# A change to a kernel

A Trainium2 kernel in raw Bass. Each change is traced through the code before it is run; then its result is given, and at the end why.

## The inputs

From the reference program:

~~~python
D_MODEL = 1024
BATCH = 1
SEQ = 128
DEPTH = 2
DEC_BATCH = 1
DEC_SEQ = 256
PAST_LEN = 128
F32 = jnp.float32
NEG = -1e30
GRID_W = 64
HEAD_DIM = 64
SCALE = HEAD_DIM ** -0.5
ROPE_BASE = 10000.0
EPS = 1e-6
HG_HEADS = 4
HG_DK = 64
HG_DV = 64
HG_W = HG_HEADS * HG_DK
HG_CHUNK = 16
WIN_HEADS = 6
WIN_KV = 2
WIN = 128
POOL_GROUPS = 4
POOL_GC = 64
POOL_W = POOL_GROUPS * POOL_GC
POOL_SIZES = (2, 4, 8, 16)
NA_HEADS = 4
NA_KH = 8
NA_KW = 16
NA_QW = 16
NA_SPAN = NA_QW + NA_KW
QBLK = 128
N_BRANCH = 4
BRANCH_W = (HG_W, WIN_HEADS * HEAD_DIM, POOL_W, NA_HEADS * HEAD_DIM)
MIX_W = sum(BRANCH_W)
IN_SIZES = (HG_W, HG_W, HG_W, HG_W, HG_W,
            WIN_HEADS * HEAD_DIM, WIN_KV * HEAD_DIM, WIN_KV * HEAD_DIM,
            POOL_W,
            NA_HEADS * HEAD_DIM, NA_HEADS * HEAD_DIM, NA_HEADS * HEAD_DIM)
IN_COLS = sum(IN_SIZES)
N_EXPERTS = 32
TOP_K = 4
D_EXPERT = 256
D_SHARED = 256
ROUTED_SCALE = 2.5
MOE_BLK = 128
~~~

The reference program's inputs, by name, type and shape:

~~~text
x_prompt: float32 [1, 128, 1024]
x_sample: float32 [1, 256, 1024]
cache_win_k: float32 [1, 2, 128, 2, 64]
cache_win_v: float32 [1, 2, 128, 2, 64]
cache_na_k: float32 [1, 2, 128, 4, 64]
cache_na_v: float32 [1, 2, 128, 4, 64]
state_hgrn: float32 [1, 2, 2, 4, 64, 64]
c: float32 [1, 1024]
c_ctx: float32 [1024]
w_mod: float32 [2, 1024, 6144]
b_mod: float32 [2, 6144]
norm1_g: float32 [2, 1024]
norm2_g: float32 [2, 1024]
w_in: float32 [2, 1024, 2944]
w_mgate: float32 [2, 1024, 4096]
b_mgate: float32 [2, 4096]
hg_lb: float32 [2, 2, 256]
hg_onorm: float32 [2, 64]
win_qn: float32 [2, 64]
win_kn: float32 [2, 64]
win_sink: float32 [2, 6]
pool_w: float32 [2, 4, 64, 64]
pool_scale: float32 [2, 256]
na_qn: float32 [2, 64]
na_kn: float32 [2, 64]
na_rpb: float32 [2, 4, 15, 31]
w_branch: float32 [2, 1152, 1024]
w_out: float32 [2, 1024, 1024]
w_router: float32 [2, 1024, 32]
b_router: float32 [2, 32]
w_eg: float32 [2, 32, 1024, 256]
w_eu: float32 [2, 32, 1024, 256]
w_ed: float32 [2, 32, 256, 1024]
w_sg: float32 [2, 1024, 256]
w_su: float32 [2, 1024, 256]
w_sd: float32 [2, 256, 1024]
~~~

## The kernel

This version passes the check below. Parts that the changes do not touch are left out, as marked.

~~~python
import concourse.bass as bass
from concourse import mybir
from contextlib import ExitStack
import itertools
F32 = mybir.dt.float32
ALU = mybir.AluOpType
ACT = mybir.ActivationFunctionType
AX = mybir.AxisListType
P = 128
D = 1024
KC = D // P
T = 384
# ... lines 13 to 28 left out
DSLOT = 2 * D
HB = P // 2
# ... lines 31 to 33 left out
NBANK = 4
# ... lines 35 to 54 left out
class Cursor:
    def __init__(self, order):
        self.order, self.at = order, 0
    def next(self):
        i = self.order[self.at]
        self.at = (self.at + 1) % len(self.order)
        return i
    def restart(self, order=None):
        self.at = 0
        if order is not None:
# ... lines 65 to 71 stand in the diff
    for q, kind in enumerate(PAIR_KINDS):
        if kind == "f":
            jobs.append((full, (2 * q, 2 * q + 1)))
            unit_of[full] = 2 * q
            full += 1
        else:
            for h in range(2):
                jobs.append((half, (2 * q + h,)))
                unit_of[half] = 2 * q + h
                half += 1
    assert full == FULL - 1 and half == NE
    unit_of[FULL - 1] = 2 * len(PAIR_KINDS)
    return jobs, unit_of
JOBS, UNIT_OF = expert_plan()
NPAIR = len(PAIR_KINDS)
NSTAT = 2 * NPAIR
NU = NSTAT + 2 * (1 + EXTRA)
NUX = NU + 2
LOOP_PAIR = 9
DEEP = 5
# ... lines 92 to 99 stand in the diff
    return (1 + x + (x >= LOOP_JOB)) % 4
def loop_slot(l):
    return JOB_SLOTS[l][LOOP_JOB % NSLOT]
LOOP_DOWN = (1 + LOOP_JOB) % 4
# ... lines 104 to 119 left out
def attention_fill(l):
# ... lines 121 to 123 left out
    for part in plan:
        step = []
        for x in part:
            step.append(("mod", i) if x == "m" else ("unit", int(x, 16)))
            i += x == "m"
        steps.append(step)
    assert i == len(ATT_MODS[l])
    return steps
def slot_plan():
    free, slots, jobs = list(range(NSLOT)), [], []
    for l in range(DEPTH):
        order, held = [], {}
        def take(name):
            held[name] = free.pop(0)
            order.append(held[name])
        def give(name):
            free.append(held.pop(name))
# ... lines 141 to 163 left out
        slots.append(order)
        jobs.append(free + [held["shared"]])
# ... lines 166 to 182 left out
def build(nc, A, O):
    ctx = ExitStack()
    with ctx:
        def sb(name, shape):
            return ctx.enter_context(nc.sbuf_tensor(name, shape, F32))
        def sem(name):
            return ctx.enter_context(nc.semaphore(name))
# ... lines 190 to 230 left out
        def ib(name, shape, dt):
            return ctx.enter_context(nc.sbuf_tensor(name, shape, dt))
# ... lines 233 to 248 left out
        h2_d = nc.dram_tensor("h2_rows", [T, D], F32, kind="Internal").ap()
        sum_d = [nc.dram_tensor(f"expert_sums{b}", [2 * T, D // 2], F32, kind="Internal").ap() for b in range(2)]
        arena = sb("arena", [P, 11520])
# ... lines 252 to 267 left out
        S = ar(2, SROW, HD)
# ... lines 269 to 298 left out
        ups = [ar(P), ar(P)]
        aa = [ar(P), ar(P)]
        aT = [ar(P), ar(P)]
        hN = ar(NT, D)
# ... lines 303 to 308 stand in the diff
        above, at_rank, rank_unit = (rank_tiles[:, NE * k:NE * k + NE] for k in range(3))
        rank_rows = rank_tiles[:, 3 * NE:5 * NE]
        key_of, rank_of, cap_of, unit_of_rank = (small[0:NE, 56 + k:57 + k] for k in range(4))
        warmed = small[:, 62:63]
        merged_flat = merged[:, :, :].rearrange("p a b -> p (a b)")
        eq = merged_flat[:, 0:NT * TOPK * NE]
        extra_after = merged_flat[0:1, 0:EXTRA * NE].rearrange("p (a b) -> p a b", b=NE)
        XL = merged_flat[:, 4 * T:4 * T + D]
        row_hot = arena[:, used[0] - DSLOT - D:used[0] - DSLOT][:, 0:NT * TOPK * HB].rearrange("p (a b) -> p a b", b=HB)
        unit_hot, unit_token, unit_weight = (x[:, 0:NT * TOPK * NUX].rearrange("p (a b) -> p a b", b=NUX) for x in
                                             (XT[0].rearrange("p a b -> p (a b)"), XT[1].rearrange("p a b -> p (a b)"), XL))
        nat_flat = nat[:, :, :].rearrange("p a b -> p (a b)")
        dslots = [nat_flat[:, 0:DSLOT], nat_flat[:, DSLOT:2 * DSLOT], dslot_arena,
                  hT[:, :, :].rearrange("p a b -> p (a b)")[:, 0:DSLOT]]
        acc_flat = yT[:, 0:8, :].rearrange("p a b -> p (a b)")
        acc = acc_flat.rearrange("p (t n) -> p t n", n=D)
        acc_second = merged_flat.rearrange("p (t n) -> p t n", n=D)
# ... lines 326 to 329 left out
        Ysh = acc_flat.rearrange("p (t n) -> p t n", n=D // 2)
        vb = [ctx.enter_context(nc.psum_tensor(f"vb{i}", [P, 512], F32)) for i in range(NBANK)]
        ab = [ctx.enter_context(nc.psum_tensor(f"ab{i}", [P, 512], F32)) for i in range(NBANK)]
# ... lines 333 to 337 left out
        vfull = [sem(f"vfull{i}") for i in range(NBANK)]
        vfree = [sem(f"vfree{i}") for i in range(NBANK)]
        afull = [sem(f"afull{i}") for i in range(NBANK)]
        afree = [sem(f"afree{i}") for i in range(NBANK)]
# ... lines 342 to 395 left out
        gb_ready = sem("gb_ready")
        gb_free = sem("gb_free")
        merged_ready = sem("merged_ready")
        sc_ready = sem("sc_ready")
        hid_full = [sem("hid_full0"), sem("hid_full1")]
        si_ready = sem("si_ready")
        a_ready = sem("a_ready")
        at_ready = sem("at_ready")
        acc_ready = sem("acc_ready")
        chosen_ready = sem("chosen_ready")
        logits_ready = sem("logits_evacuated")
        rank_hot_ready, rank_rows_ready = sem("ranks_one_hot_ready"), sem("units_and_capacities_ready")
        h2_stored = sem("h2_stored")
        entries_ready = sem("entries_ready")
# ... lines 410 to 413 left out
        dfreed = [sem(f"down_slot_freed{i}") for i in range(4)]
# ... lines 415 to 421 left out
        shared_full = [sem(f"shared_rows_full{i}") for i in range(2)]
        shared_ready = sem("shared_ready")
        shared_stored = sem("shared_stored")
        rows_out = [sem(f"rows_gathered{i}") for i in range(DEEP)]
# ... lines 426 to 439 left out
        def head_scales(eng, ops, k):
# ... lines 441 to 445 left out
            eng.drain()
# ... lines 447 to 454 left out
        def _(sp):
            cur = Cursor(SLOTS[0])
            def load(parts, s=None):
                s = cur.next() if s is None else s
# ... lines 459 to 465 left out
            for l in range(DEPTH):
# ... lines 467 to 483 left out
                def branch_and_gate(p, u):
                    two, nb = PASSES[p], u // 4
                    if u % 8 == 0:
                        def rows(s):
                            at, parts = 0, []
                            for b in two:
                                y0, n = BRANCH_CHUNKS[b][0], len(BRANCH_CHUNKS[b])
                                parts.append((s[:, 512 * at:512 * (at + n)].rearrange("p (c n) -> p c n", c=n),
# ... lines 492 to 496 left out
                    load(lambda s: [(s[:, 2048 * k:2048 * (k + 1)].rearrange("p (c n) -> p c n", c=KC),
                                     layer("w_mgate").rearrange("(p c) n -> p c n", c=KC)[
                                         :, :, D * b + 256 * nb:D * b + 256 * nb + 256])
# ... lines 500 to 511 left out
                for kind, x in itertools.chain(*attention_fill(l)):
                    if kind == "mod":
                        mods([ATT_MODS[l][x]])
                    elif x % 4 == 0:
# ... lines 516 to 527 left out
                def load_down(i, src):
                    sp.wait_ge(dfreed[i], 1).then_inc(dfreed[i], -1)
# ... lines 530 to 552 left out
        def _(pool):
# ... lines 554 to 560 left out
            def add(index, b, out):
                pool.wait_ge(yj_ready, 1).then_inc(yj_ready, -1)
                pool.indirect_dma_start(sum_d[b], bass.IndirectOffsetOnAxis(ap=index.bitcast(U32), axis=0), Y[b], None,
                                        bounds_check=2 * T - 1, oob_is_err=False, compute_op=ALU.add).then_inc(out, 16)
            for l in range(DEPTH):
# ... lines 566 to 572 left out
                def window(dst, src, h, edge):
                    n = PADU - edge + 1
                    nc.gpsimd.tensor_tensor(dst[..., edge:n], src[..., edge - h:n - h], src[..., edge + h:n + h], ALU.add)
                    pool.drain()
                def mean(g, s):
                    q = slice(64 * (g % 2), 64 * (g % 2) + 64)
                    nc.gpsimd.tensor_tensor(s[q, lo:hi], s[q, lo:hi], inv[q, g // 2, lo:hi], ALU.mult)
                    pool.drain()
                    nc.gpsimd.tensor_tensor(u[q, g // 2, lo:hi], s[q, lo:hi], u[q, g // 2, lo:hi], ALU.subtract)
                    pool.drain()
                nc.gpsimd.tensor_tensor(s2[:, :, 1:PADU], u[:, :, 0:PADU - 1], u[:, :, 1:PADU], ALU.add)
                pool.drain()
# ... lines 585 to 592 left out
                pool.drain().then_inc(pooled_ready, 1)
                pool.wait_ge(head_roots_ready, 1).then_inc(head_roots_ready, -1)
                head_scales(pool, nc.gpsimd, 1)
                pool.drain().then_inc(na_ready_pe, 1)
                pool.sem_inc(na_ready_act, 1)
                for n in range(SHARED // 2):
                    pool.wait_ge(ups_ready, 1).then_inc(ups_ready, -1)
                    nc.gpsimd.tensor_tensor(aa[n % 2], si[n % 2], ups[n % 2], ALU.mult)
                    pool.drain().then_inc(a_ready, 1)
                for b in range(2):
                    nc.gpsimd.memset(XG[b], 0.0)
                pool.drain()
                pool.wait_ge(h2_stored, 16).then_inc(h2_stored, -16)
                pool.wait_ge(table_ready, 1).then_inc(table_ready, -1)
                for q in range(DEEP):
                    gather(row_index[:, q:q + 1], q, rows_out[q])
                pool.wait_ge(shared_stored, 32).then_inc(shared_stored, -32)
                pool.wait_ge(sums_zeroed, 16).then_inc(sums_zeroed, -16)
                for u in range(NSTAT - 2):
                    if u == 2 * (LOOP_PAIR - 2):
# ... lines 613 to 615 left out
                        pool.drain()
# ... lines 617 to 620 left out
                    if u == 2 * LOOP_PAIR:
                        with pool.Fori(0, job_rounds(pool)) as j:
                            for b in range(2):
                                add(sum_now[:, b:b + 1], b, late_sums_out)
                            pool.drain().then_inc(yj_free[0], 1)
# ... lines 626 to 628 left out
                            pool.drain()
                            pool.wait_ge(late_rows_read, 1).then_inc(late_rows_read, -1)
                            gather_late(late_rows_out)
                            pool.drain().then_inc(late_rows_in[l], 1)
# ... lines 633 to 644 left out
        def _(pe):
            v, a, sl = Cursor(range(NBANK)), Cursor(range(NBANK)), Cursor(SLOTS[0])
            release = []
            def mm(out, lhsT, rhs, start, stop, last=False):
                i = nc.tensor.matmul(out, lhsT, rhs, start=start, stop=stop, skip_group_check=True)
                if release and not last:
                    i.then_inc(release.pop(0), 1)
                return i
            def group(ring, body):
                b = ring.next()
                banks, full, free = (vb, vfull, vfree) if ring is v else (ab, afull, afree)
                pe.wait_ge(free[b], 1).then_inc(free[b], -1)
                last = body(banks[b])
                last.then_inc(full[b], 1)
            def slot():
                s = sl.next()
                if freed[s] in release:
# ... lines 662 to 664 left out
            def flush():
                while release:
                    pe.drain().then_inc(release.pop(0), 1)
            def run(out, pairs, chunks=False):
                for k, (x, y) in enumerate(pairs):
                    if chunks:
                        pe.wait_ge(h_ready, 1).then_inc(h_ready, -1)
                    last = mm(out, x, y, k == 0, k == len(pairs) - 1, k == len(pairs) - 1)
# ... lines 673 to 677 left out
            def mean_square():
                def squares(o):
                    for c in range(KC):
                        pe.wait_ge(sq_ready, 1).then_inc(sq_ready, -1)
                        last = mm(o[:, 0:T], c_("ones"), sq[:, c, :], c == 0, c == KC - 1, c == KC - 1)
# ... lines 683 to 686 left out
            def up(b, x, w):
                pe.wait_ge(vfree[b], 1).then_inc(vfree[b], -1)
                wu = w[:, :].rearrange("p (c k n) -> p c k n", c=KC, k=2)
                for c in range(KC):
                    for k in range(2):
                        last = mm(vb[b][HB * k:HB * k + HB, 0:2 * P], x(c), wu[:, c, k, :], c == 0, c == KC - 1, c == KC - 1)
                last.then_inc(hid_full[b], 1)
# ... lines 694 to 705 stand in the diff
                x = XL if b is None else XG[b]
                group(a, lambda o: trans(o, [x[:, P * c:P * c + P] for c in range(4 * g, 4 * g + 4)]))
            for i in range(4):
                pe.sem_inc(dfreed[i], 1)
# ... lines 710 to 712 left out
            for l in range(DEPTH):
                v.restart(), a.restart()
                def mod_block():
                    s, w = slot()
                    def block(o):
                        for c in range(KC):
                            q = 32 * (c % 4)
                            last = mm(o[q:q + 32, :], scT[:, c, :], wview(w)[:, c, :], c < 4, c >= 4, c == KC - 1)
                        return last
                    group(a, block)
                    release.append(freed[s])
                def mod_turned(rows=mod_rows):
                    pe.wait_ge(mod_rows_ready, 1).then_inc(mod_rows_ready, -1)
                    def fold(o):
                        for n in range(4):
                            last = mm(o[:, 2 * n:2 * n + 2], rows[:, P * n:P * n + P], c_("fold")[:, 0:2], True, True, True)
# ... lines 729 to 731 left out
                def project(i):
# ... lines 733 to 746 left out
                    if i + 1 == len(GROUPS) or GROUPS[i + 1][0] != b:
                        release.append(freed[s])
# ... lines 749 to 761 left out
                for r in range(2):
# ... lines 763 to 770 left out
                    for t in ((0, 1, 2), (0, 2, 1))[r]:
                        pe.wait_ge(vx_ready, 1).then_inc(vx_ready, -1)
                        for pr in range(2):
                            def ds(o):
                                for h2 in range(2):
                                    h = 2 * pr + h2
                                    last = mm(o[64 * h2:64 * h2 + 64, :], kdN[:, t, 64 * h:64 * h + 64], VX[:, h, :],
# ... lines 778 to 782 left out
                    def pair_of_banks():
                        banks = [v.next(), v.next()]
                        for b in banks:
                            pe.wait_ge(vfree[b], 1).then_inc(vfree[b], -1)
                        return banks
                    for t in range(NT):
                        banks = pair_of_banks()
                        for pr in range(2):
                            for h2 in range(2):
                                last = mm(vb[banks[h2]][:, P * pr:P * pr + P], KE[64 * h2:64 * h2 + 64, pr, P * t:P * t + P],
                                          QE[64 * h2:64 * h2 + 64, pr, P * t:P * t + P], True, True, True)
                                if pr == 1:
                                    last.then_inc(vfull[banks[h2]], 1)
                    for t in range(NT):
                        pe.wait_ge(att_ready, 1).then_inc(att_ready, -1)
                        banks = pair_of_banks()
                        for pr in range(2):
                            for h2 in range(2):
                                h = 2 * pr + h2
                                mm(vb[banks[h2]][:, P * pr:P * pr + P].rearrange("p (a b) -> p a b", b=HD), attS[t][:, h, :],
                                   nat[:, t, HD * h:HD * h + HD].unsqueeze(1).to_broadcast([P, 2, HD]), pr == 0, False)
                        for pr in range(2):
                            for g in range(4):
                                row = TC * t + 2 * g + (t > 0) + r
                                for h2 in range(2):
                                    q = slice(64 * h2, 64 * h2 + 64)
                                    last = mm(vb[banks[h2]][32 * g:32 * g + 32, P * pr:P * pr + P],
                                              QX[q, pr, P * t + 32 * g:P * t + 32 * g + 32],
                                              S[q, pr, row:row + 2, :].rearrange("p a b -> p (a b)"), False, True, True)
                                    if pr == 1 and g == 3:
                                        last.then_inc(vfull[banks[h2]], 1)
                pe.wait_ge(pooled_ready, 1).then_inc(pooled_ready, -1)
                for k in range(2):
                    def pmap(o):
                        for h2 in range(2):
                            q = slice(64 * h2, 64 * h2 + 64)
                            mm(o[q, 0:P], poolw[q, k, :], uT[q, k, 8:8 + P], True, True)
                            last = mm(o[q, P:T], poolw[q, k, :], uT[q, k, 152:152 + 256], True, True)
# ... lines 821 to 865 left out
                def scores(j):
                    at = [head_place(i)[:4] for i in PAIRS[j]]
                    for t in range(NT):
                        banks = [v.next(), v.next()]
                        for b in banks:
                            pe.wait_ge(vfree[b], 1).then_inc(vfree[b], -1)
                        for part in range(1 if t == 0 else 2):
                            for b, (qc, kc, cc, p0) in zip(banks, at):
# ... lines 874 to 876 left out
                                last = mm(vb[b][:, n0:n1], qkT[q, qc, P * t:P * t + P], keys, True, True, True)
                                if part == (t > 0):
                                    last.then_inc(vfull[b], 1)
# ... lines 880 to 895 left out
                for j, pair in enumerate(PAIRS):
# ... lines 897 to 904 left out
                    def pv(o):
                        at = [head_place(i)[4:] for i in pair]
                        for m, (vcol, _, _, op) in enumerate(at):
                            mm(o[op:op + 64, 0:P], nat[:, 0, vcol:vcol + 64], pT[m][:, 0, :], True, True)
                        for t in (1, 2):
                            for k in range(3):
                                for m, (vcol, ccol, _, op) in enumerate(at):
                                    values = (nat[:, 1, vcol:vcol + 64], nat[:, 2, vcol:vcol + 64], vc[:, ccol:ccol + 64])[k]
                                    last = mm(o[op:op + 64, P * t:P * t + P], values, pT[m][:, 1 + 3 * (t - 1) + k, :],
# ... lines 914 to 916 left out
                pe.drain().then_inc(attention_done, 1)
# ... lines 918 to 925 left out
                for c in range(KC):
                    group(v, lambda o: run(o[:, 0:T], [(wview(wo[k // 4][1], 4)[:, k % 4, c:D:KC], merged[:, k, :])
                                                       for k in range(KC)]))
                release.extend([freed[wo[0][0]], freed[wo[1][0]]])
# ... lines 930 to 936 left out
                def router(o):
                    for c in range(KC):
                        pe.wait_ge(h_ready, 1).then_inc(h_ready, -1)
                        q = NE * (c % 4)
                        last = mm(o[q:q + NE, 0:T], wr[:, c, :], hT[:, c, :], c < 4, c >= 4, c == KC - 1)
# ... lines 942 to 944 left out
                def scores_by_token(o):
                    for t in range(NT):
                        last = mm(o[:, NE * t:NE * t + NE], logits[:, P * t:P * t + P], c_("fold"), True, True, True)
# ... lines 948 to 957 left out
                pe.wait_ge(vfree[3], 1).then_inc(vfree[3], -1)
                o = vb[3]
# ... lines 960 to 963 left out
                run(o[0:NE, P:P + 2], [(chosen[:, u, :], c_("ones")[:, 0:2]) for u in range(NT)]).then_inc(vfull[3], 1)
                tokens_turned(3)
                pe.wait_ge(rank_hot_ready, 1).then_inc(rank_hot_ready, -1)
                pe.wait_ge(vfree[2], 1).then_inc(vfree[2], -1)
                mm(vb[2][:, 0:NE], c_("token")[0:NE, 0:1].to_broadcast([NE, P]), at_rank, True, True, True).then_inc(vfull[2], 1)
                tokens_turned(4)
                pe.wait_ge(rank_rows_ready, 1).then_inc(rank_rows_ready, -1)
                pe.wait_ge(vfree[1], 1).then_inc(vfree[1], -1)
                mm(vb[1][:, 0:2 * NE], c_("ones")[0:NE, :], rank_rows, True, True, True).then_inc(vfull[1], 1)
                tokens_turned(5)
                v.restart(), a.restart()
                def down_slot(i):
                    pe.wait_ge(dloaded[i], 16).then_inc(dloaded[i], -16)
                    return dslots[i]
                sg, wg = slot()
                def unit_tables(o):
                    n = NT * TOPK
                    for x in range(n):
                        for at, w in ((0, unit_token), (NUX, unit_weight)):
                            for k in range(2):
                                last = mm(o[HB * k:HB * k + HB, at:at + NUX], row_hot[:, x, :], w[:, x, :],
                                          x == 0 and at == 0, x == n - 1 and at > 0, x == n - 1 and at > 0)
                    return last
                for n in range(SHARED):
                    if n == TABLE_AFTER:
                        pe.wait_ge(entries_ready, 1).then_inc(entries_ready, -1)
                        b = a.next()
# ... lines 991 to 1009 stand in the diff
                    if first:
                        pe.wait_ge(loaded[s], 32).then_inc(loaded[s], -32)
                    up(u % 2, lambda c: XT[u // 2 % 2][:, c, HB * (u % 2):HB * (u % 2) + HB], slots[s])
                    if last:
                        release.append(freed[s])
                def unit_down(u, i, first, last):
                    if first:
                        pe.wait_ge(dloaded[i], 16).then_inc(dloaded[i], -16)
                    down(u % 2, dslots[i])
                    if last:
                        release.append(dfreed[i])
                def late_jobs():
                    pe.wait_ge(jobs_pe, 1).then_inc(jobs_pe, -1)
                    with pe.Fori(0, job_rounds(pe)):
                        pe.wait_ge(late_rows_in[l], 1).then_inc(late_rows_in[l], -1)
                        turned(None, 0)
                        turned(None, 1)
                        pe.wait_ge(late_xt_ready, 1).then_inc(late_xt_ready, -1)
                        pe.wait_ge(loaded[loop_slot(l)], 32).then_inc(loaded[loop_slot(l)], -32)
                        for u in range(2):
                            up(u, lambda c: XT[1 - LOOP_PAIR % 2][:, c, HB * u:HB * u + HB], slots[loop_slot(l)])
                        release.append(freed[loop_slot(l)])
                        flush()
                        hidden(0)
                        hidden(1)
                        pe.wait_ge(dloaded[LOOP_DOWN], 16).then_inc(dloaded[LOOP_DOWN], -16)
                        down(0, dslots[LOOP_DOWN])
                        down(1, dslots[LOOP_DOWN])
                        release.append(dfreed[LOOP_DOWN])
                        flush()
                before = None
                for x, (_, units) in enumerate(JOBS):
# ... lines 1042 to 1046 left out
                    for u in units:
# ... lines 1048 to 1051 left out
                        if u // 2 + 1 < NPAIR:
                            if u % 2 == 0:
                                rows_gathered(u // 2 + 1)
                            turned((u // 2 + 1) % DEEP, u % 2)
                        hidden(u % 2)
# ... lines 1057 to 1061 left out
                def last_pair_down():
# ... lines 1063 to 1066 left out
                    for k in range(2):
                        pe.wait_ge(vfree[2 + k], 1).then_inc(vfree[2 + k], -1)
                        for i in range(2):
                            for b in range(2):
                                last = mm(vb[2 + k][HB * b:HB * b + HB, :], aT[b][:, HB * i:HB * i + HB],
                                          dslots[w[b]][:, D * i + 512 * k:D * i + 512 * k + 512], i == 0, i == 1, i == 1)
                        last.then_inc(vfull[2 + k], 1)
                    release.extend([dfreed[w[0]], dfreed[w[1]]])
# ... lines 1075 to 1080 left out
                sums = [(v, v.next()) for _ in range(4)] + [(a, a.next()) for _ in range(4)]
                for c, (ring, b) in enumerate(sums):
                    bank, free = (vb[b], vfree[b]) if ring is v else (ab[b], afree[b])
                    pe.wait_ge(free, 1).then_inc(free, -1)
                    for k in range(2):
                        mm(bank[HB * k:HB * k + HB, 0:T], Ylast[:, k, c:D // 2:KC], last_hot, True, False)
                for c, (ring, b) in enumerate(sums):
                    bank, full = (vb[b], vfull[b]) if ring is v else (ab[b], afull[b])
                    for t in range(NT):
                        if c == 0:
                            pe.wait_ge(acc_added, 1).then_inc(acc_added, -1)
                        last = mm(bank[:, P * t:P * t + P], acc[:, t, c:D:KC], ident, False, t == NT - 1)
                    last.then_inc(full, 1)
# ... lines 1094 to 1096 left out
        def _(act):
            a = Cursor(range(NBANK))
            f = nc.scalar.activation
            def empty(body):
                b = a.next()
                act.wait_ge(afull[b], 1).then_inc(afull[b], -1)
                body(ab[b]).then_inc(afree[b], 1)
            def tell(s):
                act.drain().then_inc(s, 1)
            def warm(fn):
                act.drain()
                f(warmed, c_("eps"), fn)
            for b in range(NBANK):
# ... lines 1110 to 1118 left out
            for l in range(DEPTH):
# ... lines 1120 to 1168 left out
                def projected(i):
# ... lines 1170 to 1172 left out
                    elif tr:
                        k = (c0 - 1920) // P
                        def padded(o):
                            f(uT[:, k, 8:8 + P], o[:, 0:P], ACT.Copy)
                            return f(uT[:, k, 152:152 + 256], o[:, P:T], ACT.Copy)
                        empty(padded)
                    else:
                        empty(lambda o: f(nat[:, t, nat_col(c0):nat_col(c0) + n], o[:, 0:n], ACT.Copy))
                def gates(two, u):
                    act.wait_ge(gb_free, 1).then_inc(gb_free, -1)
                    col = two[u // 2 % 2] * KC + 2 * (u // 4) + u % 2
                    empty(lambda o: f(gb[u % 2], o[:, 0:T], ACT.Sigmoid, bias=s_("bmg")[:, col:col + 1]))
                    tell(gb_ready)
                for r in range(2):
# ... lines 1187 to 1203 left out
                    for i, t in enumerate(((0, 1, 2), (0, 2, 1))[r]):
                        if i > 0:
                            act.wait_ge(vx_read, 1).then_inc(vx_read, -1)
                        elif l == 0 and r == 0:
# ... lines 1208 to 1237 left out
                for t in range(NT):
                    for k in range(2):
                        empty(lambda o: f(qkT[:, 4 * k:4 * k + 4, P * t:P * t + P],
                                          o[:, :].rearrange("p (a b) -> p a b", b=P), ACT.Copy))
# ... lines 1242 to 1259 left out
                for j, pair in enumerate(PAIRS):
                    for m in range(2):
                        empty(lambda o: f(pT[m][:, 0:4, :], o[:, :].rearrange("p (a b) -> p a b", b=P), ACT.Copy))
                        empty(lambda o: f(pT[m][:, 4:7, :], o[:, 0:T].rearrange("p (a b) -> p a b", b=P), ACT.Copy))
# ... lines 1264 to 1270 left out
                    def out_of(o):
                        for i in pair:
                            yc, op = head_place(i)[6:]
                            last = f(yT[op:op + 64, yc, :], o[op:op + 64, 0:T], ACT.Copy)
                        return last
                    empty(out_of)
# ... lines 1277 to 1285 left out
                held = [a.next() for _ in GAP_MODS[l][2:]]
                shift(1)
                empty(lambda o: f(logits, o[:, 0:T], ACT.Copy))
                tell(logits_ready)
                for b in held:
                    act.wait_ge(afull[b], 1).then_inc(afull[b], -1)
                    f(mod_pair[0], ab[b][:, :], ACT.Copy).then_inc(afree[b], 1)
                    tell(mod_rows_ready)
                empty(lambda o: f(sc[:, :, :], o[:, 0:NT * NE].rearrange("p (a b) -> p a b", b=NE), ACT.Sigmoid))
                tell(sc_ready)
                for t in range(NT):
                    for g in range(2):
                        empty(lambda o: f(hN[:, t, 512 * g:512 * g + 512], o[:, :], ACT.Copy))
                act.drain()
                act.dma_start(h2_d.rearrange("(t p) n -> p t n", p=P), hN[:, :, :]).then_inc(h2_stored, 16)
                warm(ACT.Silu)
                a.restart()
# ... lines 1303 to 1337 stand in the diff
                        for g in range(2):
                            turned(1 - LOOP_PAIR % 2, g, late_xt_ready, late_rows_read)
                        for u in range(2):
                            silus(u).then_inc(si_ready, 1)
                        for u in range(2):
                            transposed(u)
                for u in range(NSTAT):
# ... lines 1345 to 1347 left out
                    if u // 2 + 1 < NPAIR:
                        turned((u // 2 + 1) % 2, u % 2)
# ... lines 1350 to 1360 left out
        def _(dve):
            v = Cursor(range(NBANK))
            vec = nc.vector
            def settle():
                dve.drain()
            def tell(s):
                dve.drain().then_inc(s, 1)
            def empty(body):
                b = v.next()
                dve.wait_ge(vfull[b], 1).then_inc(vfull[b], -1)
                body(vb[b]).then_inc(vfree[b], 1)
            for b in range(NBANK):
                dve.sem_inc(vfree[b], 1)
# ... lines 1374 to 1382 left out
            dve.drain().then_inc(x_ready, KC)
            for l in range(DEPTH):
# ... lines 1385 to 1407 left out
                def modulated(lm, b):
# ... lines 1409 to 1413 left out
                    empty(add)
# ... lines 1415 to 1422 left out
                def norm(k):
                    for c in range(KC):
                        for g, (t0, t1) in enumerate(((0, P), (P, T))):
                            last = vec.scalar_tensor_tensor(hT[:, c, t0:t1], xT[:, c, t0:t1], modA[:, k, c, g:g + 1],
# ... lines 1427 to 1449 left out
                for t in range(NT):
                    empty(lambda o: vec.tensor_copy(nat[:, t, 0:256], o[:, 0:256]))
# ... lines 1452 to 1462 left out
                for r in range(2):
# ... lines 1464 to 1502 left out
                    for t in ((0, 1, 2), (0, 2, 1))[r]:
                        b0, b1 = v.next(), v.next()
                        dve.wait_ge(vfull[b0], 1).then_inc(vfull[b0], -1)
                        dve.wait_ge(vfull[b1], 1).then_inc(vfull[b1], -1)
                        dve.sem_inc(vx_read, 1)
                        order = range(TC) if r == 0 else range(TC - 1, -1, -1)
                        for c in order:
                            row = TC * t + c + (t > 0)
                            for pr, b in ((0, b0), (1, b1)):
                                last = vec.scalar_tensor_tensor(
# ... lines 1513 to 1516 left out
                        dve.sem_inc(vfree[b0], 1)
                        dve.sem_inc(vfree[b1], 1)
# ... lines 1519 to 1528 left out
                    for t in range(NT):
                        banks = [v.next(), v.next()]
                        for b in banks:
                            dve.wait_ge(vfull[b], 1).then_inc(vfull[b], -1)
# ... lines 1533 to 1541 left out
                        for h2, b in enumerate(banks):
                            dst = oN[:, t, h2:4:2, :]
                            vec.scalar_tensor_tensor(dst, heads_of(b, 1), parity[:, 1:2], dst, ALU.mult, ALU.add)\
                                .then_inc(vfree[b], 1)
# ... lines 1546 to 1706 left out
                dve.wait_ge(vfull[3], 1).then_inc(vfull[3], -1)
# ... lines 1708 to 1727 left out
                dve.wait_ge(vfull[2], 1).then_inc(vfull[2], -1)
                ranked = vb[2][0:1, 0:NE]
                vec.tensor_scalar(job_expert[:, 0:NE], ranked, float(FAR), None, ALU.add)
                vec.tensor_scalar(job_expert[:, NE:NE + 1], ranked[:, FULL - 1:FULL], float(FAR), None, ALU.add)\
                    .then_inc(vfree[2], 1)
# ... lines 1733 to 1741 left out
                vec.tensor_scalar(block_of[:, :, :], pos, float(HB), None, ALU.is_ge)
                dve.wait_ge(vfull[1], 1).then_inc(vfull[1], -1)
                vec.tensor_copy(unit_and_cap, vb[1][:, 0:2 * NE]).then_inc(vfree[1], 1)
                settle()
                vec.scalar_tensor_tensor(key, cap, -float(HB), cnt, ALU.mult, ALU.add)
                for k in range(2, T // HB):
                    vec.scalar_tensor_tensor(block_of[:, :, :], pos, float(HB * k), block_of[:, :, :], ALU.is_ge, ALU.add)
                    settle()
                vec.tensor_scalar(nextra, key, 1.0, None, ALU.is_ge)
                vec.tensor_scalar(place[:, :, :], block_of[:, :, :], 1.0 - HB * P, None, ALU.mult)
# ... lines 1752 to 1760 left out
                dve.sem_inc(vfree[3], 1)
# ... lines 1762 to 1798 left out
                vec.tensor_tensor(row_hot, row_k.unsqueeze(2).to_broadcast([P, n, HB]),
                                  c_("jobs")[:, 0:HB].unsqueeze(1).to_broadcast([P, n, HB]), ALU.is_equal)
# ... lines 1801 to 1817 left out
                def weighted(b, g):
                    dve.wait_ge(si_ready, 1).then_inc(si_ready, -1)
                    vec.scalar_tensor_tensor(aa[b], vb[b][:, P:2 * P], g, si[b], ALU.mult, ALU.mult)\
                        .then_inc(vfree[b], 1)
                    tell(a_ready)
                def out_rows(b, dst):
                    dve.wait_ge(vfull[2 + b], 1).then_inc(vfull[2 + b], -1)
                    vec.tensor_copy(dst, vb[2 + b][:, :]).then_inc(vfree[2 + b], 1)
                def unit_rows(b):
                    dve.wait_ge(yj_free[b], 1).then_inc(yj_free[b], -1)
                    out_rows(b, Y[b])
                    tell(yj_ready)
                def unit_indices():
                    dve.wait_ge(tables_full, 1).then_inc(tables_full, -1)
                    o = ab[TABLE_BANK]
                    for k in range(2):
                        q = slice(HB * k, HB * k + HB)
                        vec.tensor_scalar(row_index[q, :], o[q, k:NUX:2], float(FAR), None, ALU.add)
                        vec.tensor_scalar(sum_index[q, :], o[q, 0:NUX], float(FAR + T * k), None, ALU.add)
                    dve.drain().then_inc(table_ready, 1)
                    vec.tensor_copy(unit_gate[:, :], o[:, NUX:2 * NUX]).then_inc(afree[TABLE_BANK], 1)
                for n in range(SHARED // 2, SHARED):
# ... lines 1840 to 1848 stand in the diff
                        unit_rows((u - 1) % 2)
                        with dve.Fori(0, job_rounds(dve)) as j:
                            for b in range(2):
                                weighted(b, unit_gate[:, bass.ds(2 * j + (NSTAT + b), 1)])
                            for b in range(2):
# ... lines 1854 to 1860 left out
                for t in range(SHARED):
                    vec.tensor_scalar(last_hot[:, HB * t:HB * t + HB], c_("jobs")[:, 0:HB], last_token, -float(HB * t),
                                      ALU.subtract, ALU.is_equal)
                for k in range(2):
                    out_rows(k, Ylast[:, k, :])
# ... lines 1866 to 1872 left out
                spare = Cursor(range(NBANK))
                for _ in TAIL_MODS if l == 0 else ():
                    spare.next()
                left = list(range(KC))
                def take_sum(add):
                    c = left.pop(0)
                    if c < KC // 2:
                        return empty(add)
                    b = spare.next()
# ... lines 1882 to 1889 left out
def constants():
# ... lines 1891 to 1928 left out
    put("eps", np.full((P, 1), EPS))
# ... lines 1930 to 1936 left out
def kernel(**inputs):
# ... lines 1938 to 1952 left out
    wm = a["w_mod"].reshape(L_, D, 6, P, KC)
    h["w_mod"] = np.swapaxes(wm, -1, -2).reshape(L_, D, 6 * D)
    bm = a["b_mod"].reshape(L_, 6, P, KC).transpose(0, 2, 1, 3)
    sink = np.concatenate([a["win_sink"], np.full((L_, 4), NEG, np.float32)], axis=1)
# ... lines 1957 to 1970 left out
    h["zeros"] = np.zeros((2 * T, D // 2), np.float32)
# ... lines 1972 to 2000 left out
~~~

## The check

Each version is built for the chip and then run in the instruction-level simulator with its race detector on. The run must end, and the outputs must be finite and agree with the reference within bounds. A version can fail by a data race, a semaphore race, a deadlock, NaN or inf, wrong values, a read of memory that it has not written, or a refusal by the build. The simulator fills memory that was never written with NaN and refuses most reads of bytes that still belong to an earlier tile.

## Change 1, to the kernel above

~~~diff
--- before.py
+++ after.py
@@ -65,7 +65,7 @@
             self.order = order
 FULL = 8
 EXTRA = 18
-PAIR_KINDS = "fhhfh" * 3 + "fhhh"
+PAIR_KINDS = "hfhhf" * 3 + "hfhh"
 def expert_plan():
     jobs, unit_of = [], [0] * NE
     full, half = 0, FULL
@@ -92,8 +92,8 @@
 LOOP_JOB = sum(units[0] < 2 * LOOP_PAIR for _, units in JOBS)
 SHARED = T // HB
 PIECE = 1024
-TABLE_AFTER = 3
-TABLE_BANK = TABLE_AFTER % NBANK
+TABLE_AFTER = 4
+TABLE_BANK = (TABLE_AFTER - 1) % NBANK
 def job_slot(l, x):
     return JOB_SLOTS[l][(x + (x >= LOOP_JOB)) % NSLOT]
 def job_down(x):
@@ -303,6 +303,7 @@
         XG = [ar(D), ar(D)] + [hN[:, t, :] for t in range(NT)]
         XT = [ar(KC, P), ar(KC, P)]
         Y = [ar(D // 2), ar(D // 2)]
+        aT_shared = [Y[n // 4][:, P * (n % 4):P * (n % 4) + P] for n in range(SHARED)]
         dslot_arena = ar(DSLOT)
         logits = sq[:, 0, :]
         rank_tiles = XT[0].rearrange("p a b -> p (a b)")[0:NE, :]
@@ -694,12 +695,13 @@
             def hidden(b):
                 pe.wait_ge(a_ready, 1).then_inc(a_ready, -1)
                 group(a, lambda o: trans(o, [aa[b]]))
-            def down(b, w, full=vfull[2:]):
+            def down(b, w, full=vfull[2:], left=None):
+                left = aT[b] if left is None else left
                 pe.wait_ge(at_ready, 1).then_inc(at_ready, -1)
                 pe.wait_ge(vfree[2 + b], 1).then_inc(vfree[2 + b], -1)
                 for i in range(2):
                     for k in range(2):
-                        last = mm(vb[2 + b][HB * k:HB * k + HB, :], aT[b][:, HB * i:HB * i + HB],
+                        last = mm(vb[2 + b][HB * k:HB * k + HB, :], left[:, HB * i:HB * i + HB],
                                   w[:, D * i + 512 * k:D * i + 512 * k + 512], i == 0, i == 1, i == 1)
                 last.then_inc(full[b], 1)
             def turned(b, g):
@@ -991,19 +993,20 @@
                         pe.wait_ge(afree[b], 1).then_inc(afree[b], -1)
                         unit_tables(ab[b]).then_inc(tables_full, 1)
                     up(n % 2, lambda c: hT[:, c, HB * n:HB * n + HB], wg)
-                    if n == 0:
-                        wd_ = down_slot(0)
-                    else:
-                        down((n - 1) % 2, wd_, shared_full if n <= SHARED // 2 else vfull[2:])
-                    hidden(n % 2)
+                    if n > 0:
+                        hidden((n - 1) % 2)
                 release.extend([freed[sg], h_read])
-                down((SHARED - 1) % 2, wd_)
-                release.append(dfreed[0])
+                hidden((SHARED - 1) % 2)
+                wd_ = down_slot(0)
                 def rows_gathered(q):
                     pe.wait_ge(rows_out[q % DEEP], 16 * (l * len(range(q % DEEP, NPAIR, DEEP)) + q // DEEP + 1))
-                rows_gathered(0)
-                turned(0, 0)
-                turned(0, 1)
+                for n in range(SHARED):
+                    if n == SHARED - 2:
+                        rows_gathered(0)
+                        turned(0, 0)
+                        turned(0, 1)
+                    down(n % 2, wd_, shared_full if n < SHARED // 2 else vfull[2:], aT_shared[n])
+                release.append(dfreed[0])
                 def unit_up(u, s, first, last):
                     if u % 2 == 0:
                         pe.wait_ge(xt_ready, 1).then_inc(xt_ready, -1)
@@ -1303,35 +1306,36 @@
                 def silus(b):
                     act.wait_ge(hid_full[b], 1).then_inc(hid_full[b], -1)
                     return f(si[b], vb[b][:, 0:P], ACT.Silu)
-                def transposed(b):
-                    empty(lambda o: f(aT[b], o[:, 0:P], ACT.Copy))
+                def transposed(b, to=None):
+                    empty(lambda o: f(aT[b] if to is None else to, o[:, 0:P], ACT.Copy))
                     tell(at_ready)
                 def turned(b, g, ready=xt_ready, free=xg_free):
                     empty(lambda o: f(XT[b][:, 4 * g:4 * g + 4, :], o[:, :].rearrange("p (a b) -> p a b", b=P), ACT.Copy))
                     if g == 1:
                         act.drain().then_inc(ready, 1)
                         tell(free)
-                for n in range(SHARED):
+                for n in range(SHARED + 1):
                     b = n % 2
-                    if n == TABLE_AFTER:
-                        a.next()
                     if n < SHARED // 2:
                         silus(b)
                         f(ups[b], vb[b][:, P:2 * P], ACT.Copy).then_inc(vfree[b], 1)
                         tell(ups_ready)
-                    else:
+                    elif n < SHARED:
                         silus(b).then_inc(si_ready, 1)
-                    if 0 < n <= SHARED // 2:
-                        act.wait_ge(shared_full[1 - b], 1).then_inc(shared_full[1 - b], -1)
-                        f(Ysh[:, n - 1, :], vb[3 - b][:, :], ACT.Copy).then_inc(vfree[3 - b], 1)
-                    transposed(b)
+                    if n == TABLE_AFTER:
+                        a.next()
+                    if n > 0:
+                        transposed(1 - b, aT_shared[n - 1])
+                for n in range(SHARED // 2):
+                    act.wait_ge(shared_full[n % 2], 1).then_inc(shared_full[n % 2], -1)
+                    f(Ysh[:, n, :], vb[2 + n % 2][:, :], ACT.Copy).then_inc(vfree[2 + n % 2], 1)
+                turned(0, 0)
+                turned(0, 1)
                 act.wait_ge(shared_ready, 1).then_inc(shared_ready, -1)
                 act.drain()
                 for k in range(2):
                     act.dma_start(sum_d[0][T * k:T * k + T, :].rearrange("(t p) n -> p t n", p=HB), Ysh[HB * k:HB * k + HB, :, :])\
                         .then_inc(shared_stored, 16)
-                turned(0, 0)
-                turned(0, 1)
                 def late_jobs():
                     act.wait_ge(jobs_act, 1).then_inc(jobs_act, -1)
                     with act.Fori(0, job_rounds(act)):
@@ -1840,9 +1844,8 @@
                     if n == TABLE_AFTER:
                         unit_indices()
                     weighted(n % 2, 1.0)
-                    if n > SHARED // 2:
-                        out_rows((n - 1) % 2, Ysh[:, n - 1, :])
-                out_rows((SHARED - 1) % 2, Ysh[:, SHARED - 1, :])
+                for n in range(SHARED // 2, SHARED):
+                    out_rows(n % 2, Ysh[:, n, :])
                 tell(shared_ready)
                 for u in range(NSTAT):
                     if u == 2 * LOOP_PAIR:
~~~

### Trace

1. Hunks in order.
- `PAIR_KINDS` is reordered. It feeds `JOBS`, `UNIT_OF` and `LOOP_JOB`, and through them the slot formulas.
- `TABLE_AFTER` goes from 3 to 4, and `TABLE_BANK` becomes `(TABLE_AFTER - 1) % NBANK`.
- `aT_shared` is added: six [128,128] views in `Y[0]` and `Y[1]`.
- `down` gains a `left` operand.
- The PE shared loop now issues `hidden` one unit late. All downs follow the loop, with the first gather's `turned` calls before down 4.
- ACT `transposed` gains a destination. Its loop has seven trips, the `Ysh` copies move after the loop, and `turned` moves before the store.
- The DVE `out_rows` calls move into a separate loop after the weighting.

2. Pair plan. Old "fhhfh"*3+"fhhh" has 7 f and 12 h. New "hfhhf"*3+"hfhh" also has 2*3+1 = 7 f and 3*3+3 = 12 h. `full` ends at 7 = FULL-1 and `half` at 8+24 = 32, so the assert holds and NPAIR stays 19. Pairs 0 to 8 are hfhhfhfhh: 3 f and 6 h, so `LOOP_JOB` = 3+12 = 15, where it was 14. `LOOP_DOWN` = 16 % 4 = 0, job 14 uses down slot 15 % 4 = 3, and job 15 uses 17 % 4 = 1. The cycle 3, 0, 1 skips nothing. The last pair is still h. SP's load order and the PE job loop are partly left out, so they are not judged.

3. Table bank. `TABLE_BANK` = 3 % 4 = 3. After `a.restart()` the PE takes:
- trip 1: `hidden(0)`, bank 0
- trip 2: `hidden(1)`, bank 1
- trip 3: `hidden(0)` for unit 2, bank 2
- trip 4: tables in bank 3, then unit 3 in bank 0
- trip 5: unit 4 in bank 1
- after the loop: unit 5 in bank 2
- `turned`: banks 3 and 0

ACT takes bank 0, 1, 2 for units 0 to 2, skips bank 3 by `a.next()` at n=4, then takes 0, 1, 2 and 3, 0 for `turned`. The cursors agree, and DVE reads `ab[TABLE_BANK]`, bank 3, after `tables_full`.

4. Could ACT overwrite `si` early? `silus` of n writes `si[n%2]`, last read for n-2. In trip n-1, ACT ran `transposed` for n-2, whose `afull` wait follows `hidden`, which waited for `a_ready`, signalled after that read if the token belongs to that unit. For n=2 this is Pool's own first token, since nothing else has signalled yet. The same chain protects `aa[0]` when Pool writes unit 2.

5. Who supplies `a_ready`? Pool makes units 0 to 2: `pool.wait_ge(ups_ready, 1)`, the multiply into `aa[n % 2]`, then `pool.drain().then_inc(a_ready, 1)`. DVE makes units 3 to 5: `weighted` waits for `si_ready`, writes `aa[b]`, then `tell(a_ready)`. PE consumes with `pe.wait_ge(a_ready, 1).then_inc(a_ready, -1)`. One counter thus has two producers, and the hand-over from unit 2 to unit 3 needs an order.

6. Trips 2 and 3 by hand.
- PE trip 2: `up` for unit 2, then `hidden(1)`, which takes Pool's token 1.
- ACT trip 2: `silus(0)`, the copy to `ups[0]`, `tell(ups_ready)`, then `transposed(1, aT_shared[1])`. That needs only unit 1.
- Pool: multiply of unit 2 into `aa[0]`, token pending.
- PE trip 3: `up` for unit 3 first. It waits for `vfree[1]`, which ACT's unit 1 copy gave. It increments `hid_full[1]`.
- ACT trip 3: `silus(1).then_inc(si_ready, 1)`. ACT passed only `transposed` for unit 1 beforehand.
- DVE n=3: takes `si_ready`, writes `aa[1]`, increments `a_ready`.
- PE trip 3 continues: `hidden(0)` for unit 2 waits for `a_ready` >= 1.

7. Does anything make DVE's unit 3 token follow Pool's unit 2 token? The candidates are the waits on the chain up(3), silus(3), weighted(3): `vfree[1]`, `hid_full[1]`, `si_ready`. None depends on Pool's third multiply. In the old loop ACT trip 2 ended in `transposed` of unit 2, which depended on Pool's token, so `silus` of unit 3 came after it. The shifted ACT loop and PE order remove exactly that edge. `ups_ready` runs only from ACT to Pool and gives no return edge.

8. Consequence: the PE wait for unit 2 can be met by Pool's increment or by DVE's, with the two unordered. If DVE's comes first, PE transposes `aa[0]` while Pool may still be writing it, a data race behind the semaphore fault. Usual timing favours Pool, since up(3) is 16 matmuls long, so values may well come out right. Ordering is still unproved.

9. Units 4 and 5: both tokens come from DVE with a drain each, in its own order. ACT trip 4 `silus` follows `transposed` of unit 2, so later trips have an edge again. Only the hand-over is open.

10. `at_ready` has a single producer, ACT, so six tokens in a row are in unit order. `down` of n passes with n+1 tokens given, and `aT_shared[n]` is distinct storage, so piling up is harmless. 512/128 = 4 tiles fit `Y[0]` and two go in `Y[1]`. `unit_rows` overwrites Y only after a unit's down on PE, which completes after the shared downs in program order.

11. Bank hand-over for downs: units 0, 1, 2 use `vb[2]`, `vb[3]`, `vb[2]` with `shared_full`, copied by ACT. Units 3, 4, 5 use `vb[3]`, `vb[2]`, `vb[3]` with `vfull`, copied by DVE. Down 2 waits for ACT's copy 0, down 3 for copy 1, down 4 for copy 2. PE reaches `turned` after down 3, and ACT reaches it after copy 2: no cycle. Bank 3 of `ab` is released by `unit_indices`, which precedes DVE's `weighted` of unit 4. `XT[0]` is overwritten after the table matmuls finished in PE order.

12. Weighing: ring cursors, storage and bank hand-overs close. The open place is `a_ready` at Pool unit 2 against DVE unit 3, present in the first layer. The forecast is a semaphore race reported by the detector, with the `aa[0]` data race as the next likeliest form.

Verdict before the run: it fails with a semaphore race (chance of passing: 10 in 100).

### Result

The version failed with a data race.

~~~text
RaceCondition: Single-core race (core 0)
WRITE(arena) without proper synchronization with prior op WRITE(arena) which is DVE instruction #533, but this WRITE is only synchronized with DVE instructions through #496.
Prior Instruction I-13161 : DVE TensorTensor out=[dt.float32@arena_set+8192:[[11520, 128], [1, 768]]] in=[dt.float32@yT_set+3384:[[3456, 128], [1, 12], [0, 64]], dt.float32@con_set+3369:[[3484, 128], [0, 12], [1, 64]]] op=AluOpType.is_equal 
Current Instruction I-10777 : ACT Activation out=[dt.float32@arena_set+8192:[[11520, 128], [1, 128]]] in=[dt.float32@ab0_set:[[512, 128], [1, 128]], 0, 1, 0] func=ActivationFunctionType.Copy  update:S[afree0]++1
~~~

## Trying a fix

DVE #533 writes 768 columns of `arena` at 8192, the size of `row_hot`; the ACT copy writes 128 columns there, ordered after DVE only through #496. `row_hot` starts at `used[0] - DSLOT - D`, which is `Y[0]`, and covers `Y[0]` and half of `Y[1]`. The new `aT_shared` line puts all six tiles on it. ACT fills tiles before PE's `entries_ready` wait and table matmuls in trip 4. Tiles 0 to 2 need other storage: the last 256 columns of `Y[1]` and `aT[0]`. From tile 3 on, `hidden` follows the tables. That costs no arena space. Steps 5 to 8 also hold: `a_ready` mixes Pool's unit 2 token with DVE's unit 3 token. PE must pass Pool's token before `up` of unit 3.

~~~diff
--- before.py
+++ after.py
@@ -304,5 +304,5 @@
         XT = [ar(KC, P), ar(KC, P)]
         Y = [ar(D // 2), ar(D // 2)]
-        aT_shared = [Y[n // 4][:, P * (n % 4):P * (n % 4) + P] for n in range(SHARED)]
+        aT_shared = [Y[1][:, 2 * P:3 * P], Y[1][:, 3 * P:4 * P], aT[0], aT[1], Y[0][:, 0:P], Y[0][:, P:2 * P]]
         dslot_arena = ar(DSLOT)
         logits = sq[:, 0, :]
@@ -993,6 +993,8 @@
                         pe.wait_ge(afree[b], 1).then_inc(afree[b], -1)
                         unit_tables(ab[b]).then_inc(tables_full, 1)
+                    if n == SHARED // 2:
+                        hidden((n - 1) % 2)
                     up(n % 2, lambda c: hT[:, c, HB * n:HB * n + HB], wg)
-                    if n > 0:
+                    if n > 0 and n != SHARED // 2:
                         hidden((n - 1) % 2)
                 release.extend([freed[sg], h_read])
~~~

Units 0 to 2 now avoid `row_hot`; units 4 and 5 reuse its columns after their `hidden` matmuls, which follow the table reads. Static writes to `aT` follow the shared downs. The early `hidden` of unit 2 keeps bank order and waits only for work begun by trip 2, so it adds no cycle. Remaining risks are an earlier user of the upper `Y[1]` columns and the left-out job loops under the new `PAIR_KINDS`. Passing is more likely than not. Chance of passing: 77 in 100.

The patched version passed the check.

The pass confirms that the new tile places clear the reported overlap. It does not show that the `a_ready` race of steps 5 to 8 was real, since neither hunk ran alone and the patched version was not run on a chip. By the code the patch cures both. It gives up the delayed `hidden` of unit 2 behind `up` of unit 3; the printed lines show no further place to mend.

## Why change 1 failed

Two writes of the same bytes need an order; the message states this. Before the change `Y` was first written by `unit_rows`, after the tables, and the shared downs used `aT`. Waiting for the DVE write alone would not help, because ACT would then destroy one-hots that PE has yet to read. A chip would be harmed too (not run): the Trainium skill's overview says engines run in parallel and synchronize only through semaphores.

The trace in hindsight. Step 10 went wrong: "`aT_shared[n]` is distinct storage, so piling up is harmless". The tiles were checked against each other and against the later `unit_rows`, never against the other names of `Y`'s bytes. Step 3 put the tables in trip 4, and `unit_tables` reads `row_hot[:, x, :]`, so three of the six tiles could be written before that read.

Step 12 repeats the error when it says that "storage" closes and that `a_ready` is the open place. The verdict was right that the version fails, but it named another fault.

Steps 5 to 8 follow from the code: DVE's unit 3 increment of `a_ready` is ordered neither after PE's wait for unit 2 nor after Pool's unit 2 increment. The patched version does not have it: PE passes its wait for Pool's token before `up` of unit 3, and DVE's token follows from that `up`.

To carry over. When a change puts a new view into an existing buffer, or moves the time at which a view is written or read, compute the column range of every alias sliced from the same arena. For each alias that overlaps, show that each of its uses, from a write to the last read of that data, is ordered wholly before or wholly after each of the new view's uses, from a write to the last read of that data.
